# Down-projection row sums: new schedule, one more seven-product turn, and new staging buffers

A Trainium2 kernel in raw Bass, reviewed for correctness before it was run.

## The reference

~~~python
import jax, jax.numpy as jnp
from jax import lax
import numpy as np
D_MODEL = 2048
BATCH = 1
SEQ = 256
DEPTH = 1
N_META = 16
D_ATTN = D_MODEL // 2
N_HEADS_SB = 16
HEAD_DIM_SB = D_ATTN // N_HEADS_SB
D_POOL = D_MODEL // 4
POOL_WINDOWS = (2, 4, 8, 16)
N_POOL_GROUPS = len(POOL_WINDOWS)
POOL_GROUP_DIM = D_POOL // N_POOL_GROUPS
D_CONV = D_MODEL // 4
CONV_WIDTH = 31
D_MIX = D_ATTN + D_POOL + D_CONV
D_IN_PROJ = 3 * D_ATTN + D_POOL + 2 * D_CONV
D_FF = ((8 * D_MODEL + 3 * 256 - 1) // (3 * 256)) * 256
BLOCK_Q = 128
EPS = 1e-6
kernel_name = "hybrid_stickbreak_pool_conformer_trunk"
def rmsnorm(x, g):
    xf = x.astype(jnp.float32)
    y = xf * lax.rsqrt(jnp.mean(xf * xf, axis=-1, keepdims=True) + EPS)
    return (y * g.astype(jnp.float32)).astype(x.dtype)
def layernorm(x, g, b):
    xf = x.astype(jnp.float32)
    mu = jnp.mean(xf, axis=-1, keepdims=True)
    var = jnp.mean(jnp.square(xf - mu), axis=-1, keepdims=True)
    y = (xf - mu) * lax.rsqrt(var + EPS)
    return (y * g.astype(jnp.float32) + b.astype(jnp.float32)).astype(x.dtype)
def stick_breaking_attention(q, k, v):
    b, l, h, dh = q.shape
    pad = (-l) % BLOCK_Q
    padw = ((0, 0), (pad, 0), (0, 0), (0, 0))
    qf = jnp.pad(q.astype(jnp.float32) * (dh ** -0.5), padw)
    kf = jnp.pad(k.astype(jnp.float32), padw)
    vf = jnp.pad(v.astype(jnp.float32), padw)
    lp = l + pad
    n_blocks = lp // BLOCK_Q
    key_pos = jnp.arange(lp) - pad
    def one_block(i):
        q_blk = lax.dynamic_slice_in_dim(qf, i * BLOCK_Q, BLOCK_Q, axis=1)
        q_pos = i * BLOCK_Q + jnp.arange(BLOCK_Q) - pad
        z = jnp.einsum('bqhd,bkhd->bhqk', q_blk, kf)
        mask = (key_pos[None, :] < q_pos[:, None]) & (key_pos[None, :] >= 0)
        log_not_beta = jnp.where(mask, -jax.nn.softplus(z), 0.0)
        later = lax.cumsum(log_not_beta, axis=3, reverse=True) - log_not_beta
        weights = jnp.where(mask, jnp.exp(jax.nn.log_sigmoid(z) + later), 0.0)
        return jnp.einsum('bhqk,bkhd->bqhd', weights, vf)
    out = lax.map(one_block, jnp.arange(n_blocks))
    out = jnp.moveaxis(out, 0, 1).reshape(b, lp, h, dh)[:, pad:]
    return out.astype(v.dtype)
def multiscale_pool(u, w_pool, pool_scale):
    b, l, _ = u.shape
    uf = u.astype(jnp.float32)
    cs = jnp.pad(jnp.cumsum(uf, axis=1), ((0, 0), (1, 0), (0, 0)))
    t = jnp.arange(l)
    groups = []
    for g, w in enumerate(POOL_WINDOWS):
        lo, hi = g * POOL_GROUP_DIM, (g + 1) * POOL_GROUP_DIM
        start = jnp.maximum(t + 1 - w, 0)
        csg = cs[:, :, lo:hi]
        window_sum = csg[:, 1:] - csg[:, start]
        count = (t + 1 - start).astype(jnp.float32)[None, :, None]
        groups.append(window_sum / count - uf[:, :, lo:hi])
    pooled = jnp.stack(groups, axis=2)
    mixed = jnp.einsum('blgc,gcd->blgd', pooled, w_pool.astype(jnp.float32))
    mixed = mixed.reshape(b, l, D_POOL) * pool_scale.astype(jnp.float32)
    return mixed.astype(u.dtype)
def conformer_conv(u_glu, w_dw, b_dw, ln_g, ln_b, w_pw):
    a, gate = jnp.split(u_glu, 2, axis=-1)
    u = a * jax.nn.sigmoid(gate)
    y = lax.conv_general_dilated(
        u, w_dw[:, None, :].astype(u.dtype), window_strides=(1,),
        padding=[(CONV_WIDTH - 1, 0)],
        dimension_numbers=('NWC', 'WIO', 'NWC'),
        feature_group_count=D_CONV) + b_dw
    y = layernorm(y, ln_g, ln_b)
    y = jax.nn.silu(y)
    return y @ w_pw
def setup_inputs(seed: int = 0) -> dict:
    key = jax.random.key(seed)
    ks = jax.random.split(key, 20)
    f32 = jnp.float32
    def nrm(k, shape, scale):
        return jax.random.normal(k, shape, f32) * scale
    def gain(k, shape):
        return 1.0 + 0.05 * jax.random.normal(k, shape, f32)
    return {
        "x": nrm(ks[0], (BATCH, SEQ, D_MODEL), 1.0),
        "meta_tokens": nrm(ks[1], (N_META, D_MODEL), 1.0),
        "pre_mix_g": gain(ks[2], (DEPTH, D_MODEL)),
        "w_in": nrm(ks[3], (DEPTH, D_MODEL, D_IN_PROJ), D_MODEL ** -0.5),
        "w_pool": nrm(ks[4], (DEPTH, N_POOL_GROUPS, POOL_GROUP_DIM, POOL_GROUP_DIM), POOL_GROUP_DIM ** -0.5),
        "pool_scale": gain(ks[5], (DEPTH, D_POOL)),
        "w_dw": nrm(ks[6], (DEPTH, CONV_WIDTH, D_CONV), CONV_WIDTH ** -0.5),
        "b_dw": nrm(ks[7], (DEPTH, D_CONV), 0.02),
        "conv_ln_g": gain(ks[8], (DEPTH, D_CONV)),
        "conv_ln_b": nrm(ks[9], (DEPTH, D_CONV), 0.02),
        "w_pw": nrm(ks[10], (DEPTH, D_CONV, D_CONV), D_CONV ** -0.5),
        "mix_out_g": gain(ks[11], (DEPTH, D_MIX)),
        "w_out": nrm(ks[12], (DEPTH, D_MIX, D_MODEL), D_MIX ** -0.5),
        "post_mix_g": gain(ks[13], (DEPTH, D_MODEL)),
        "pre_ffn_g": gain(ks[14], (DEPTH, D_MODEL)),
        "w_gate": nrm(ks[15], (DEPTH, D_MODEL, D_FF), D_MODEL ** -0.5),
        "w_up": nrm(ks[16], (DEPTH, D_MODEL, D_FF), D_MODEL ** -0.5),
        "w_down": nrm(ks[17], (DEPTH, D_FF, D_MODEL), D_FF ** -0.5),
        "post_ffn_g": gain(ks[18], (DEPTH, D_MODEL)),
    }
def reference(x, meta_tokens, pre_mix_g, w_in, w_pool, pool_scale, w_dw, b_dw,
              conv_ln_g, conv_ln_b, w_pw, mix_out_g, w_out, post_mix_g,
              pre_ffn_g, w_gate, w_up, w_down, post_ffn_g):
    b = x.shape[0]
    meta = jnp.broadcast_to(meta_tokens[None].astype(x.dtype), (b, N_META, D_MODEL))
    h = jnp.concatenate([meta, x], axis=1)
    l = h.shape[1]
    splits = [D_ATTN, 2 * D_ATTN, 3 * D_ATTN, 3 * D_ATTN + D_POOL]
    for i in range(DEPTH):
        u = rmsnorm(h, pre_mix_g[i])
        proj = u @ w_in[i]
        q, k, v, u_pool, u_conv = jnp.split(proj, splits, axis=-1)
        heads = (b, l, N_HEADS_SB, HEAD_DIM_SB)
        o_attn = stick_breaking_attention(q.reshape(heads), k.reshape(heads), v.reshape(heads))
        o_attn = o_attn.reshape(b, l, D_ATTN)
        o_pool = multiscale_pool(u_pool, w_pool[i], pool_scale[i])
        o_conv = conformer_conv(u_conv, w_dw[i], b_dw[i], conv_ln_g[i], conv_ln_b[i], w_pw[i])
        g = mix_out_g[i]
        merged = jnp.concatenate([
            rmsnorm(o_attn, g[:D_ATTN]),
            rmsnorm(o_pool, g[D_ATTN:D_ATTN + D_POOL]),
            rmsnorm(o_conv, g[D_ATTN + D_POOL:]),
        ], axis=-1)
        h = h + rmsnorm(merged @ w_out[i], post_mix_g[i])
        u = rmsnorm(h, pre_ffn_g[i])
        ff = (jax.nn.silu(u @ w_gate[i]) * (u @ w_up[i])) @ w_down[i]
        h = h + rmsnorm(ff, post_ffn_g[i])
    return h[:, N_META:]
_drawn_inputs = setup_inputs
def setup_inputs(seed=0):
    import zlib
    import numpy as np
    out = dict(_drawn_inputs(seed))
    spreads = {}
    factors = {'pool_scale': 2.684, 'b_dw': 3.513, 'conv_ln_b': 7.02}
    for name, (base, spread) in spreads.items():
        noise = np.random.default_rng([zlib.crc32(name.encode()), seed]).standard_normal(out[name].shape)
        drawn = base * np.exp(spread * noise) if base else spread * noise
        out[name] = __import__('jax').numpy.asarray(drawn.astype(out[name].dtype))
    for name, factor in factors.items():
        out[name] = (out[name] * factor).astype(out[name].dtype)
    return out
~~~

## The kernel before

This version passed the check below.

Parts that the change does not touch are left out, as marked.

~~~python
from contextlib import ExitStack
import concourse.bass as bass
from concourse import mybir
F32 = mybir.dt.float32
F32R = mybir.dt.float32r
ALU = mybir.AluOpType
ACT = mybir.ActivationFunctionType
AX = mybir.AxisListType
P = 128
EPS = 1e-6
NEG = -1e30
WSLOTS = 4
CK = 4
BLK = 256
DCOLS = 512
LAG = 3
WARM_LOAD, WARM_SUM, WARM_ROWS, WARM_FFN = 5, 2, 10, 23
def build_trunk(nc, x, meta, pre_mix_g, w_in, w_pool, pool_scale, w_dw, b_dw, conv_ln_g, conv_ln_b, w_pw,
                mix_out_g, w_out, post_mix_g, pre_ffn_g, w_gate, w_up, w_down, post_ffn_g, out):
    _, SEQ, D = x.shape
    META = meta.shape[0]
    TOK = META + SEQ
    NQ = SEQ // P
    KT = D // P
    TAPS, DC = w_dw.shape[1], w_dw.shape[2]
    NPG, PG = w_pool.shape[1], w_pool.shape[2]
    DP = NPG * PG
    DA = D - DP - DC
    DH = 64
    FF = w_gate.shape[2]
    FT = FF // P
    CT = DC // P
    PT = DP // P
    KPAD = 3 * P
    GROUPS = DA // BLK
    HPG = BLK // DH
    assert NQ == 2 and P < TOK - P and TOK <= KPAD and PG == P
    Q_CONV = 0
    Q_POOL = Q_CONV + 4 * CK
    Q_ATT = Q_POOL + 2 * CK
    PER_G = 3 * CK
    Q_OUT = Q_ATT + GROUPS * PER_G
    FIRST = 5
    NOB = D // BLK
    Q_FFN = Q_OUT + NOB * CK
    NFB = FF // BLK
    Q_DOWN = Q_FFN + 2 * CK * NFB
    DN = D // DCOLS
    DCH = FT
    SC = (Q_ATT + PER_G)
    C_POOL, C_A, C_GATE = 3 * DA, 3 * DA + DP, 3 * DA + DP + DC
    def pair_at(n):
        g, h = n // HPG, n % HPG
        if g == GROUPS - 1:
            return Q_OUT + 1 + 4 * (h // 2)
        return SC + PER_G * g + 1 + 4 * (h // 2)
    NH = GROUPS * HPG
    PAIRS = NH // 2
    PAIR_AT = {pair_at(n): n // 2 for n in range(0, NH, 2)}
    SUMS, VALUES, NEAR = 3, 4, 2
    VT_AT = {SC + PER_G * g - 1: g for g in range(GROUPS)}
    Q_TAPS = Q_POOL + CK
    TAP_FROM = 3 * CK
    POOL_AT = Q_POOL + 2 * CK + LAG + 1
    TAP_ORDER = [(w, t) for pair in range(CT // 2) for w in range(TAPS) for t in (2 * pair, 2 * pair + 1)]
    TAPS_AT, n_taps = {}, 0
    for q in range(TAP_FROM, SC + PER_G + 4):
        many = 0 if q in (POOL_AT, POOL_AT + 1, pair_at(2) + SUMS + NEAR - 1) else 1 if q - NEAR in PAIR_AT else 2 if q + 1 - SUMS - NEAR in PAIR_AT else 4
        TAPS_AT[q] = range(n_taps, min(n_taps + many, len(TAP_ORDER)))
        n_taps = TAPS_AT[q].stop
    assert n_taps == len(TAP_ORDER)
    VEC_AT = CK
    HALF, QUART = D // 2, D // 4
    MSEG = P // META
    XBANKS = 6
    PE_MIX = Q_POOL + 12
    PE_SSP = Q_POOL + 16
    PE_LNM = Q_TAPS + TAPS - 1
    PE_LNV = PE_LNM + 4
    PE_PW = PE_LNV + 9
    PE_SSC = PE_PW + 6
    PE_SSA = Q_OUT + 13
    X_AGAIN = Q_OUT + 14
    OUT_K = KT // 2
    SIDE_G = DN_OUT = D // DCOLS
    OUT_G = 2 * DN_OUT
    OC = OUT_K // 2
    KT0 = {True: DA // P, False: 0}
    pool_bank = [0, 5]
    OUT_PIECES = [[slice(0, D // 2), slice(D // 2, D)],
                  [slice(0, D // 2), slice(D // 2, 3 * D // 4), slice(3 * D // 4, 7 * D // 8), slice(7 * D // 8, D)]]
    LAST = 4
    WIDE = 2 * DCOLS
    DW = D // WIDE
    NFG = FF // DCOLS
    NG = NFG + DW
    SEVEN_F, SEVEN_U = (0, 1, 2, 3), (11, 12, 13, 14, 15, 16, 17, 18, 19)
    SUM_AT = {4: 11, 10: 12, 12: 13, 18: 14, 22: 15, 24: 16, 28: 17, 32: 18, 36: 19}
    SUM_NO = {d: i for i, d in enumerate(SUM_AT.values())}
    F_SUM_AT = {10: 0, 12: 1, 13: 2, 14: 3}
    WITH_SPARE, WITH_SLOTS = range(1, 10), range(1, 9)
    ROUND = ["PPPPPPPP"] + ["PZPZPZZP" if g in WITH_SPARE else "PPZPZPZP" for g in range(1, NFG)] + ["PPPPZPPZPPZPPZPZPZPZPP", "PPPZPZPZPZPZPZPZPZPZPP"]
    BEGIN = [Q_FFN + KT * g for g in range(NFG)] + [Q_DOWN + FT * n for n in range(DW)]
    END = Q_DOWN + DW * FT
    def in_turn(g):
        sevens = list(SEVEN_F if g < NFG else SEVEN_U)[:ROUND[g].count("Z")]
        plain = sorted((d for d in range(len(ROUND[g])) if d not in sevens), key=lambda d: g < NFG or d not in SEVEN_U)
        return [(sevens if c == "Z" else plain).pop(0) for c in ROUND[g]]
    TURNS = [in_turn(g) for g in range(NG)]
    SEVENS = [(g, d) for g in range(NG) for d, c in zip(TURNS[g], ROUND[g]) if c == "Z"]
    SEVEN_NO = {gd: z for z, gd in enumerate(SEVENS)}
    SEVENS_TO = [sum(1 for k, _ in SEVENS if k <= g) for g in range(NG)]
    FOLD = [2 * ROUND[g].rindex("Z") + 1 if "Z" in ROUND[g] else -1 for g in range(NG)]
    QUARTERS = [(0, 0), (0, 1), (1, 0), (1, 1)]
    INNER_AT = 5
    FOLDS_F = len(QUARTERS) * (NFG - 1)
    assert DW == 2 and ROUND[NG - 1].endswith("P" * (LAST // 2)) and all(d in SUM_NO for d in SEVEN_U)
    def place_of(q):
        g = max(g for g in range(NG) if BEGIN[g] <= q)
        ch = q - BEGIN[g]
        return g, ch, TURNS[g][ch // 2]
    IN_PRODUCT = {BEGIN[g] + 3: g for g in WITH_SPARE}
    IN_FOLD = {BEGIN[g + 1] + 1: g for g in WITH_SPARE}
    BY_POOL = sorted([*IN_PRODUCT, *IN_FOLD])
    POOL_NO = {q: i for i, q in enumerate(BY_POOL)}
    def lo_by_dve(q):
        return q + 1 - sum(1 for a in BY_POOL if a <= q)
    def buffers_of(z):
        g, d = SEVENS[z]
        return (z - SEVENS_TO[g - 1] + 1) % 2 if g in WITH_SPARE else 0
    def before_in_buffers(z):
        return max((y for y in range(z) if buffers_of(y) == buffers_of(z)), default=None)
    RSLOTS = WSLOTS + 2
    RAW_AT, RAW_BEFORE, RAW_COUNT = {}, {}, {}
    last_in = {r: Q_FFN - WSLOTS + r for r in range(WSLOTS)}
    counts = {r: 16 * (Q_FFN // WSLOTS) if r < WSLOTS else 0 for r in range(RSLOTS)}
    for q in range(Q_FFN, END):
        if q % 2 == 0:
            last_in.update({r: last_in.get(r, -1) for r in range(WSLOTS, RSLOTS)})
            roomy = place_of(q)[0] in WITH_SLOTS
            at = min(range(0, RSLOTS if roomy else WSLOTS, 2), key=lambda r: last_in[r])
        r = at + q % 2
        counts[r] += 32 if place_of(q)[0] < NFG else 16
        RAW_AT[q], RAW_BEFORE[q], RAW_COUNT[q] = r, last_in[r], counts[r]
        last_in[r] = q
    assert Q_FFN % WSLOTS == 0
    def raw_at(q):
        return q % WSLOTS if q < Q_FFN else RAW_AT[q]
    def landed(q):
        return 16 * (q // WSLOTS + 1) if q < Q_FFN else RAW_COUNT[q]
    with ExitStack() as ctx:
        top = [(nc.sbuf_base + 63) // 64 * 64]
        def place(nbytes):
            at = top[0]
            top[0] += nbytes
            return at
        def sb_at(name, shape, dt, at):
            return nc.alloc_sbuf_tensor_at(name, shape, dt, offset=at)
        CE = CK * BLK
        CST = 640
        raw = sb_at("raw", [P, WSLOTS, CE], F32, place(4 * WSLOTS * CE))
        w_hi = sb_at("w_hi", [P, WSLOTS, CE], F32R, place(4 * WSLOTS * CE))
        w_lo = sb_at("w_lo", [P, WSLOTS, CE], F32R, place(4 * WSLOTS * CE))
        a_in = place(4 * KT * 2 * TOK)
        u = sb_at("u", [P, KT, 2, TOK], F32R, a_in)
        uf = sb_at("uf", [P, KT, 2, SEQ], F32R, a_in)
        gmix = sb_at("gmix", [P, D], F32, a_in + 4 * (KT * 2 * TOK - D))
        gbc = sb_at("gbc", [P, D], F32, a_in)
        a_acc, a_sums = a_in + 4 * D, a_in + 4 * D + 4 * NQ * WIDE
        f_acc = [sb_at("f_acc0", [P, NQ, WIDE], F32, a_acc), sb_at("f_acc1", [P, NQ, WIDE], F32, a_sums)]
        IN_U = (a_in + 8 * KT * TOK - a_sums) // (24 * P)
        sums_u = sb_at("sums_u", [P, IN_U, 3, 2, P], F32R, a_sums)
        rows_d = f_acc[0][:, 0, 0:2 * SEQ].rearrange("p (k t) -> p k t", k=2)
        sums_d = f_acc[0][:, 0, 2 * SEQ:2 * SEQ + 4 * P].rearrange("p (s t) -> p s t", s=4)
        a_xt = place(4 * KT * SEQ)
        ysb = sb_at("ysb", [P, NQ, D], F32, a_xt)
        tx = sb_at("tx", [P, 4, DCOLS], F32, a_xt)
        t_lo = sb_at("t_lo", [P, 4, DCOLS], F32R, a_xt)
        t_hi = sb_at("t_hi", [P, 4, DCOLS], F32R, a_xt + 16 * DCOLS)
        a_inner = top[0] + 4 * KT * SEQ + 4 * CST
        a_spare = a_inner + 4 * 4 * max(WITH_SPARE) * 2 * SEQ
        tx2 = sb_at("tx2", [P, 4, DCOLS], F32, a_spare)
        t_lo2 = sb_at("t_lo2", [P, 4, DCOLS], F32R, a_spare)
        t_hi2 = sb_at("t_hi2", [P, 4, DCOLS], F32R, a_spare + 16 * DCOLS)
        sums_of, hi_of, lo_of = (tx, tx2), (t_hi, t_hi2), (t_lo, t_lo2)
        raw_x = sb_at("raw_x", [P, 2, CE], F32, a_inner + 4 * 4 * max(WITH_SLOTS) * 2 * SEQ)
        def raw_of(q):
            r = raw_at(q)
            return raw[:, r, :] if r < WSLOTS else raw_x[:, r - WSLOTS, :]
        def raw_pair(q):
            r = raw_at(q)
            return raw[:, r:r + 2, :] if r < WSLOTS else raw_x[:, :, :]
        rows_u = tx[:, 0, :].rearrange("p (k t) -> p k t", k=2)
        sums_w = tx[:, 1, :].rearrange("p (s t) -> p s t", s=4)
        xs = sb_at("xs", [P, NQ, D], F32, a_xt)
        diag = xs[:, 0, 0:NQ * P].rearrange("p (m t) -> p m t", m=NQ)
        a_y = place(4 * KT * SEQ)
        h2rows = sb_at("h2rows", [P, NQ, D], F32, a_y)
        sums_f = sb_at("sums_f", [P, len(SEVEN_F), 4, 2, P], F32R, a_y)
        gated = [sb_at("gated0", [P, DCOLS], F32, a_in + 4 * KT * 2 * SEQ), sb_at("gated1", [P, DCOLS], F32, a_inner + 4 * FT * 2 * SEQ)]
        assert 4 * DCOLS <= 8 * KT * (TOK - SEQ)
        sums_y = sb_at("sums_y", [P, max(len(SEVEN_U) - IN_U, 1), 3, 2, P], F32R, a_y)
        assert 32 * P * len(SEVEN_F) <= 4 * KT * SEQ and 24 * P * (len(SEVEN_U) - IN_U) <= 4 * KT * SEQ
        side = sb_at("side", [P, KT * SEQ], F32, a_y)
        a_c = place(4 * CST)
        cst = sb_at("cst", [P, CST], F32, a_c)
        cst_r = sb_at("cst_r", [P, CST], F32R, a_c)
        a_ff = place(4 * FT * 2 * SEQ)
        place(4 * DCOLS)
        assert a_inner == a_ff and a_spare + 32 * DCOLS <= a_ff + 4 * FT * 2 * SEQ
        ffn = sb_at("ffn", [P, FT, 2, SEQ], F32R, a_ff)
        AR = (FT - KT) * 2 * SEQ
        arena = sb_at("arena", [P, AR], F32, a_ff + 4 * KT * 2 * SEQ)
        arena_r = sb_at("arena_r", [P, AR], F32R, a_ff + 4 * KT * 2 * SEQ)
        assert top[0] <= nc.sbuf_usable_end
        def carve(tensor, at, *dims):
            n = 1
            for d in dims:
                n *= d
            ap = tensor[:, at:at + n]
            if len(dims) == 2:
                ap = ap.rearrange("p (a b) -> p a b", a=dims[0])
            if len(dims) == 3:
                ap = ap.rearrange("p (a b c) -> p a b c", a=dims[0], b=dims[1])
            return ap, at + n
        ident, c = carve(cst, 0, P)
        ones, c = carve(cst, c, P)
        NV = 3 * KT + PT + 3 * CT
        NB = NV - KT
        vec, c = carve(cst, c, NV)
        dw, c = carve(cst, c, TAPS * CT)
        eps, c = carve(cst, c, 1)
        ss0, c = carve(cst, c, 3)
        ssx, c = carve(cst, c, NQ, 2)
        ident_r, _ = carve(cst_r, c, P)
        blk, c = carve(cst, c, P)
        r0, c = carve(cst, c, 3)
        ssd, c = carve(cst, c, NQ, DN)
        sst, c = carve(cst, c, NQ)
        rd, c = carve(cst, c, NQ)
        ra, c = carve(cst, c, NQ)
        ssy, c = carve(cst, c, NQ, DN)
        ssr, c = carve(cst, c, NQ)
        r1, c = carve(cst, c, NQ)
        ssh, c = carve(cst, c, NQ)
        r2c, c = carve(cst, c, NQ)
        assert c <= CST
        V_PRE, V_MIX, V_FFN = 0, KT, 2 * KT
        V_PS, V_BDW = 3 * KT, 3 * KT + PT
        V_LNG, V_LNB = V_BDW + CT, V_BDW + 2 * CT
        wpw, c = carve(side, 0, CT, DC)
        wpl, c = carve(side, c, NPG, PG)
        sq4, c = carve(side, c, CT, SEQ)
        xmt = sq4[:, 0, :].rearrange("p (k t) -> p k t", k=KT)
        xmg = sq4[:, 1, :].rearrange("p (k t) -> p k t", k=KT)
        acc_o, c = carve(side, c, SEQ)
        sq_o, c = carve(side, c, SEQ)
        assert c <= KT * SEQ
        GP = TAPS - 1
        SM = TOK - META + (TOK - P) + (TOK - 2 * P)
        S0, S1, S2 = 0, TOK - META, TOK - META + TOK - P
        glu, c = carve(arena, 0, CT, GP + TOK)
        xsm = arena[:, c:c + D // MSEG]
        cy, c = carve(arena, c, CT, SEQ)
        mf, c = carve(arena, c, CT, SEQ)
        mask, c = carve(arena, c, SM)
        negtri_r, _ = carve(arena_r, c, P)
        negtri, c = carve(arena, c, P)
        negones_r, _ = carve(arena_r, c, P)
        negones, c = carve(arena, c, P)
        rside, c = carve(arena, c, SEQ)
        qb, kb, vb, vT = [None] * 2, [None] * 2, [None] * 2, [None] * 2
        grow, e = carve(arena, c, P)
        vrow, e = carve(arena, e, P)
        drow, e = carve(arena, e, P)
# ... lines 276 to 305 left out
        ps = ctx.enter_context(nc.psum_tensor("ps", [P, 8, 512], F32))
        def sem(name):
            return ctx.enter_context(nc.semaphore(name))
# ... lines 309 to 356 left out
        def acc_of(m, cols):
            n = cols.start // WIDE
            return f_acc[n][:, m, cols.start - n * WIDE:cols.stop - n * WIDE]
        def quarter(g, m, j):
            return ps[:, 4 * (g % 2) + 2 * j + m, :]
# ... lines 362 to 375 left out
        SCALED = ((1, 0, 12, 16), (2, 1, 6, 10), (3, 1, 10, 16))
# ... lines 377 to 528 left out
        def _(act):
# ... lines 530 to 753 left out
            def silu(b):
                for m in range(NQ):
# ... lines 756 to 761 left out
                    act.wait_ge(f_turned, b)
                    act.activation(gated[m][:, :], quarter(b, m, 0), ACT.Silu, scale=r2c[:, m:m + 1]).then_inc(silu_done, 1)
            def inner_hi(b):
                act.wait_ge(f_turned, b + 1)
                act.copy(ffn[:, 4 * b:4 * b + 4, 0, :],
                         ps[:, 4 * (b % 2) + 2:4 * (b % 2) + 4, :].rearrange("p b (c t) -> p (b c) t", c=2)).then_inc(f_hi, 1)
            def input_sums_hi(i):
                act.wait_ge(s_step, 5 * (i + 1))
                act.wait_ge(h2_kept, 16 * NQ)
                act.wait_ge(h2_sq, NQ)
                act.copy(sums_f[:, i, :, 0, :], sums_w).then_inc(s_hi, 2)
            def first_half_hi(q):
                slot = q % WSLOTS
                act.wait_ge(raw_landed[raw_at(q)], landed(q))
                act.wait_ge(chunks_used, q - WSLOTS + 1)
                act.copy(w_hi[:, slot, 0:DCOLS], raw_of(q)[:, 0:DCOLS]).then_inc(hi_done, 1)
            def weight_sums_hi(z):
                b = buffers_of(z)
                for h in range(2):
                    act.wait_ge(t_made, 3 * z + h + 2)
                    act.copy(hi_of[b][:, 2 * h:2 * h + 2, :], sums_of[b][:, 2 * h:2 * h + 2, :]).then_inc(t_hi_done, 1)
            def row_sums_hi(d):
                i = SUM_NO[d] + len(SEVEN_F)
                act.wait_ge(s_step, 5 * (i + 1))
                if (NFG, d) not in SEVEN_NO:
                    act.wait_ge(chunks_used, Q_DOWN + 2 * TURNS[NFG].index(d) + 1)
                act.copy(three_sums_of(d, 0), sums_d[:, 0:3, :]).then_inc(s_hi, 1)
                act.copy(ffn[:, 2 * d, 0, P:SEQ], sums_d[:, 3, :]).then_inc(s_hi, 1)
            def squares(g, m, j, k):
                if k:
                    act.wait_ge(dsq_done, k)
                c = 2 * (g - NFG) + j
                act.activation(tx[:, 0, :], quarter(g, m, j), ACT.Square,
                               accum_out=ssd[:, m, c:c + 1]).then_inc(dsq_done, 1)
            def first_block_kept(g):
                act.wait_ge(t_used, 4 * SEVENS_TO[g])
                x0 = tx[:, 0, :] if g < NFG else f_acc[g - NFG][:, 0, 0:DCOLS]
                act.copy(x0, sevens_bank(g, 0)).then_inc(x0_kept, 1)
            for q in range(Q_FFN + 10, END + 4):
                if q in IN_FOLD:
                    first_block_kept(IN_FOLD[q])
                if q < END:
                    g, ch, d = place_of(q)
                    z = SEVEN_NO.get((g, d))
                    if z is not None and ch % 2 == 0:
                        first_half_hi(q)
                    elif q in IN_PRODUCT:
                        if g > 1:
                            split(q)
                        silu(g - 1)
                        if g == 1:
                            split(q)
                        weight_sums_hi(z)
                    else:
                        split(q)
                        if z is not None:
                            weight_sums_hi(z)
                    if g == 0 and ch == 10:
                        row_squares(1)
                    if g == 0 and ch == 11:
                        act.wait_ge(h2_sq, NQ)
                        inv_rms(r2c, ssh, D, r2c_done)
                        act.preload_act_table_set("silu_and_others")
                    if 1 <= g <= NFG and ch == 3 and q not in IN_PRODUCT:
                        silu(g - 1)
                    if 1 <= g <= NFG and ch == INNER_AT:
                        inner_hi(g - 1)
                    if g == 0 and ch - 1 in F_SUM_AT:
                        input_sums_hi(F_SUM_AT[ch - 1])
                    if g == NFG and ch - 1 in SUM_AT:
                        row_sums_hi(SUM_AT[ch - 1])
                    if g == NFG and ch == 4:
                        act.preload_act_table_set("natural_log_exp_and_others")
                        act.wait_ge(chunks_used, Q_DOWN)
                        act.dma_start(gbc[:, :], post_ffn_g.to_broadcast([P, D])).then_inc(gbc_landed, 16)
                g, ch, d = place_of(q - 4)
                if ch == FOLD[g] and q not in IN_FOLD:
                    first_block_kept(g)
                if g == NFG and ch == FT - 1:
                    for k, (m, j) in enumerate(QUARTERS):
                        act.wait_ge(fold_done, FOLDS_F + k + 1)
                        squares(g, m, j, k)
            for k, (m, j) in enumerate(QUARTERS):
                if k < len(QUARTERS) - 1:
                    act.wait_ge(fold_done, FOLDS_F + len(QUARTERS) + k + 1)
                else:
                    act.wait_ge(half_made, len(QUARTERS))
                squares(NG - 1, m, j, len(QUARTERS) + k)
                if j == 1:
                    act.wait_ge(sst_done, m + 1)
                    inv_rms(rd[:, m:m + 1], sst[:, m:m + 1], D, rd_done)
        @block.vector
        def _(dve):
            def split_lo(q, slot):
                dve.wait_ge(hi_done, q + 1)
                dve.tensor_tensor(w_lo[:, slot, :], raw_of(q), hi_view(w_hi[:, slot, :]),
                                  ALU.subtract).then_inc(lo_done, 1)
            def split(q):
                split_lo(q, q % WSLOTS)
            for m in range(NQ):
                dve.wait_ge(x_landed[m], 16)
                dve.scalar_tensor_tensor(xs[:, m, 0:HALF], xr[:, m, 0:HALF], 1.0, xr[:, m, 0:HALF], ALU.mult, ALU.mult,
                                         accum_out=ssx[:, m, 0:1]).then_inc(ss_dve, 1)
                dve.wait_ge(ss_dve, 2 * m + 1)
                dve.wait_ge(ss_act, m + 2)
                dve.tensor_tensor(ss0[:, m:m + 1], ssx[:, m, 0:1], ssx[:, m, 1:2], ALU.add).then_inc(ss_dve, 1)
                dve.wait_ge(r0_done, m + 2)
                dve.wait_ge(const_ready, 1)
                dve.tensor_scalar(diag[:, m, :], ident, r0[:, m:m + 1], None, ALU.mult).then_inc(diag_made, 1)
            def input_tiles(kts):
                for kt in kts:
                    dve.wait_ge(u_hi, kt + 1)
                    dve.scalar_tensor_tensor(u[:, kt, 1, META:TOK], x_turned(kt), vec[:, V_PRE + kt:V_PRE + kt + 1],
                                             hi_view(u[:, kt, 0, META:TOK]), ALU.mult, ALU.subtract).then_inc(u_lo, 1)
            dve.wait_ge(half_hi, 1)
            dve.tensor_tensor(w_lo[:, 0, 0:DCOLS], raw[:, 0, 0:DCOLS], hi_view(w_hi[:, 0, 0:DCOLS]),
                              ALU.subtract).then_inc(half_lo, 1)
            input_tiles(range(0, 2))
            dve.wait_ge(hi_done, 1)
            dve.tensor_tensor(w_lo[:, 0, DCOLS:CE], raw[:, 0, DCOLS:CE], hi_view(w_hi[:, 0, DCOLS:CE]),
                              ALU.subtract).then_inc(lo_done, 1)
            input_tiles(range(2, 6))
            split(1)
            input_tiles(range(6, 10))
            split(2)
            input_tiles(range(10, 14))
            split(3)
            input_tiles(range(14, 16))
            mask2 = mask.rearrange("p (a t) -> p a t", a=1).to_broadcast([P, 2, SM])
            def masked(pr):
                dve.wait_ge(z_made, pr + 1)
                dve.tensor_tensor(zm, ps[:, 5:7, 0:SM], mask2, ALU.add).then_inc(zm_done, 1)
            def softplus(pr):
                dve.wait_ge(lg_done, pr + 1)
                dve.scalar_tensor_tensor(sp, zm, 0.0, lg, ALU.max, ALU.add).then_inc(sp_done, 1)
            def softplus_split(pr):
# ... lines 898 to 1075 left out
            def inner_product(b):
# ... lines 1077 to 1080 left out
                for m in range(NQ):
                    dve.wait_ge(silu_done, NQ * b + m + 1)
                    dve.wait_ge(r2c_done, 1)
                    if b:
                        dve.wait_ge(fold_done, len(QUARTERS) * (b - 1) + NQ + m + 1)
                        dve.wait_ge(f_turned, b)
                    dve.scalar_tensor_tensor(gated[m][:, :], quarter(b, m, 1), r2c[:, m:m + 1], gated[m][:, :],
                                             ALU.mult, ALU.mult).then_inc(p_done, 1)
            def inner_lo(b):
# ... lines 1090 to 1144 left out
            def input_sums_lo(i):
                dve.wait_ge(s_step, 5 * (i + 1))
                dve.wait_ge(s_hi, 2 * (i + 1))
                dve.tensor_tensor(sums_f[:, i, :, 1, :], sums_w, hi_view(sums_f[:, i, :, 0, :]),
                                  ALU.subtract).then_inc(s_lo, 2)
            def row_sums(d):
                dve.wait_ge(chunks_used, Q_DOWN)
                dve.wait_ge(f_lo, d // 2 + 1)
                four_sums(SUM_NO[d] + len(SEVEN_F), ffn[:, 2 * d:2 * d + 2, 0, :], ffn[:, 2 * d:2 * d + 2, 1, :], rows_d, sums_d)
            def row_sums_lo(d):
                i = SUM_NO[d] + len(SEVEN_F)
                dve.wait_ge(s_step, 5 * (i + 1))
                dve.wait_ge(s_hi, 2 * (i + 1))
                dve.tensor_tensor(three_sums_of(d, 1), sums_d[:, 0:3, :], hi_view(three_sums_of(d, 0)),
                                  ALU.subtract).then_inc(s_lo, 1)
                dve.tensor_tensor(ffn[:, 2 * d, 1, P:SEQ], sums_d[:, 3, :], hi_view(ffn[:, 2 * d, 0, P:SEQ]),
                                  ALU.subtract).then_inc(s_lo, 1)
            def folded(g, m, j):
                if g < NFG:
                    return tx[:, 2 * m + j, :]
                return f_acc[g - NFG][:, m, j * DCOLS:(j + 1) * DCOLS]
            def fold_sums(g):
                m1, m5, m7, m6 = (sevens_bank(g, k) for k in range(4))
                x0, x1, x2, x3 = (folded(g, m, j) for m, j in QUARTERS)
                dve.wait_ge(t_used, 4 * SEVENS_TO[g])
                dve.wait_ge(x0_kept, g)
                dve.tensor_tensor(x3, m6, x0, ALU.subtract).then_inc(x_step, 1)
                dve.wait_ge(x_step, 4 * g - 3)
                x12 = tx[:, 1:3, :] if g < NFG else f_acc[g - NFG].rearrange("p m (j w) -> p (m j) w", j=2)[:, 1:3, :]
                m57 = ps[:, 4 * ((g + 1) % 2) + 1:4 * ((g + 1) % 2) + 3, :]
                dve.tensor_tensor(x12, m57, x3.rearrange("p (a w) -> p a w", a=1).to_broadcast([P, 2, DCOLS]),
                                  ALU.add).then_inc(x_step, 2)
                dve.wait_ge(x_step, 4 * g - 1)
                dve.tensor_tensor(x3, m5, x2, ALU.add).then_inc(x_step, 1)
            def fold(g, m, j):
                dve.wait_ge(x_step, 4 * g)
                if g < NFG:
                    dve.wait_ge(chunks_used, BEGIN[g + 1])
                dve.tensor_tensor(quarter(g, m, j), quarter(g, m, j), folded(g, m, j),
                                  ALU.subtract if (m, j) == (1, 0) else ALU.add).then_inc(fold_done, 1)
            def fold_up(g):
                dve.tensor_tensor(ps[:, 4 * (g % 2) + 2:4 * (g % 2) + 4, :], ps[:, 4 * (g % 2) + 2:4 * (g % 2) + 4, :],
                                  tx.rearrange("p (m j) w -> p j m w", j=2)[:, 1], ALU.add).then_inc(fold_done, 2)
            def scaled_quarter(g, m, j, k):
                n = g - NFG
                dve.wait_ge(dsq_done, k + 1)
                if n < DW - 1 or (m, j) != QUARTERS[-1]:
                    dve.wait_ge(fold_done, FOLDS_F + k + 1)
                cols = slice(j * DCOLS, (j + 1) * DCOLS)
                dve.tensor_tensor(f_acc[n][:, m, cols], quarter(g, m, j),
                                  gbc[:, n * WIDE + j * DCOLS:n * WIDE + (j + 1) * DCOLS], ALU.mult).then_inc(f_done, 1)
            for q in range(Q_FFN + 10, END + 4):
                if q < END:
                    g, ch, d = place_of(q)
                    z = SEVEN_NO.get((g, d))
                    if q in IN_PRODUCT:
                        weight_sums(q, z)
                    if 1 <= g <= NFG and ch == 3:
                        dve.wait_ge(chunks_used, BEGIN[g])
                        inner_product(g - 1)
                    if z is None and q not in POOL_NO:
                        split(q)
                    elif q in IN_PRODUCT:
                        weight_sums_lo(z)
                    elif z is not None and ch % 2:
                        weight_sums(q, z)
                        split(q)
                        weight_sums_lo(z)
                    if 1 <= g <= NFG and ch == INNER_AT:
                        inner_lo(g - 1)
                    if g == 0 and ch - 1 in F_SUM_AT:
                        input_sums_lo(F_SUM_AT[ch - 1])
                    if g == 0 and ch in F_SUM_AT:
                        input_sums(F_SUM_AT[ch])
                    if g == NFG and ch - 1 in SUM_AT:
                        row_sums_lo(SUM_AT[ch - 1])
                    if g == NFG and ch in SUM_AT:
                        row_sums(SUM_AT[ch])
                g, ch, d = place_of(q - 4)
                if ch == FOLD[g]:
                    fold_sums(g)
                if g == NFG and ch == FT - 1:
                    dve.wait_ge(chunks_used, q - 3)
                    dve.wait_ge(gbc_landed, 16)
                    for m, j in QUARTERS:
                        fold(g, m, j)
                    for k, (m, j) in enumerate(QUARTERS):
                        scaled_quarter(g, m, j, k)
            last_x = f_acc[DW - 1][:, NQ - 1, DCOLS:WIDE]
            dve.wait_ge(x_step, 4 * (NG - 1))
            dve.tensor_copy(t_hi[:, 0, :], last_x).then_inc(x_hi, 1)
            dve.wait_ge(x_hi, 1)
            dve.tensor_tensor(t_lo[:, 3, :], last_x, hi_view(t_hi[:, 0, :]), ALU.subtract).then_inc(x_lo, 1)
            def last_fold(k):
                dve.wait_ge(half_made, k + 1)
                fold(NG - 1, *QUARTERS[k])
            def last_scaled(k):
                scaled_quarter(NG - 1, *QUARTERS[k], len(QUARTERS) + k)
            def token_sum(m):
                dve.wait_ge(dsq_done, len(QUARTERS) + 2 * m + 2)
                dve.tensor_reduce(sst[:, m:m + 1], ssd[:, m, :], AX.X, ALU.add).then_inc(sst_done, 1)
            def residual(m):
                dve.wait_ge(rd_done, m + 1)
                dve.wait_ge(f_done, len(QUARTERS) + 2 * m + 2)
                dve.wait_ge(h2_back[m], 16)
                for piece in OUT_PIECES[m]:
                    dve.scalar_tensor_tensor(acc_of(m, piece), acc_of(m, piece), rd[:, m:m + 1],
                                             h2rows[:, m, piece], ALU.mult, ALU.add).then_inc(res_done, 1)
            last_fold(0)
            last_fold(1)
            last_scaled(0)
            token_sum(0)
            last_scaled(1)
            last_fold(2)
            residual(0)
            last_scaled(2)
            token_sum(1)
            last_scaled(3)
            residual(1)
        @block.tensor
        def _(pe):
            def products(q, slot, kts, rhs, outs, first, last, one_bank):
                pe.wait_ge(lo_done, q + 1)
                for k, kt in enumerate(kts):
                    x_hi, x_lo = rhs(kt)
                    for m in range(2):
                        at = slice(k * BLK + m * P, k * BLK + (m + 1) * P)
                        start = first and k == 0
                        pe.matmul(outs[m], w_hi[:, slot, at], x_hi, start=start and not (one_bank and m), stop=False,
                                  skip_group_check=True)
                        pe.matmul(outs[m], w_hi[:, slot, at], x_lo, start=False, stop=False, skip_group_check=True)
                        mm = pe.matmul(outs[m], w_lo[:, slot, at], x_hi, start=False,
                                       stop=last and k == len(kts) - 1, skip_group_check=True)
                mm.then_inc(chunks_used, 1)
            def pairs(q, slot, kts, fresh, bank, first, last):
                pe.wait_ge(lo_done, q + 1)
                for k, kt in enumerate(kts):
                    if fresh:
                        pe.wait_ge(h2_lo, kt + 1)
                    for m in range(2):
                        at = slice(k * BLK + m * P, k * BLK + (m + 1) * P)
                        pe.matmul(ps[:, bank + m, :].rearrange("p (a t) -> p a t", a=2), w_hi[:, slot, at],
                                  u[:, kt, :, 0:SEQ], start=first and k == 0, stop=False, skip_group_check=True)
# ... lines 1288 to 1338 left out
            LATER = {0: [(1, range(6, 10))], 1: [(1, range(10, 12)), (0, range(12, 14)), (1, range(12, 14))],
# ... lines 1340 to 1581 left out
            def plain_products(q, quarters):
                g, ch, d = place_of(q)
                kt, chs = 2 * d + ch % 2, 2 * len(ROUND[g])
                weights_split(q)
                if g >= NFG:
# ... lines 1587 to 1633 left out
            def turn_inner(b):
                pe.wait_ge(p_done, NQ * (b + 1))
                for m in range(NQ):
                    for t in range(4):
                        at = t % 2 * SEQ + m * P
                        mm = pe.transpose(ps[:, 4 * (b % 2) + 2 + t // 2, at:at + P], gated[m][:, t * P:(t + 1) * P], ident)
                mm.then_inc(f_turned, 1)
            def idle(n):
# ... lines 1642 to 1659 left out
            for g in range(1, NG):
                if g == 1:
                    pe.wait_ge(h2_lo, CK + KT)
                else:
                    pe.wait_ge(x_step, 4 * (g - 1))
                chs = 2 * len(ROUND[g])
                for ch in range(chs if g < NG - 1 else chs - LAST):
                    q = BEGIN[g] + ch
                    if g <= NFG and ch == 2 and g not in WITH_SPARE:
                        turn_inner(g - 1)
                    if (g, TURNS[g][ch // 2]) not in SEVEN_NO:
                        plain_products(q, QUARTERS).then_inc(chunks_used, 1)
                        if g in WITH_SPARE and ch == 4:
                            seven_products(q - 2, 1)
                    elif ch % 2 == 0:
                        seven_products(q, 0 if g in WITH_SPARE and ch == 2 else None)
            late = [(0, 0, FT - LAST, FT - 1), (0, 1, FT - LAST, FT - 1), (0, 0, FT - 1, FT), (0, 1, FT - 1, FT),
                    (1, 0, FT - LAST, FT), (1, 1, FT - LAST, FT)]
# ... lines 1678 to 1687 left out
_INS = ['x', 'meta_tokens', 'pre_mix_g', 'w_in', 'w_pool', 'pool_scale', 'w_dw', 'b_dw', 'conv_ln_g', 'conv_ln_b',
        'w_pw', 'mix_out_g', 'w_out', 'post_mix_g', 'pre_ffn_g', 'w_gate', 'w_up', 'w_down', 'post_ffn_g']
def kernel(**inputs):
# ... lines 1691 to 1695 left out
    for name in _INS:
        a = np.ascontiguousarray(inputs[name])
        arrays[f"in_{name}"] = a
        args.append(nc.dram_tensor(f"in_{name}", a.shape, mybir.dt.from_np(a.dtype), kind="ExternalInput").ap())
    out = nc.dram_tensor("out", inputs["x"].shape, F32, kind="ExternalOutput").ap()
# ... lines 1701 to 1704 left out
~~~

## The change

The change lets the first down-projection pass (g = NFG) run eight of its 22 chunk pairs as seven-product turns instead of seven, by respacing the `Z` turns in `ROUND`. The row sums those turns need are computed earlier, except the one for d = 11, which stays at ch 4. The sum for d = 19, which only the second pass uses, is deferred into that pass by keying `SUM_AT` on `(g, ch)`. Since `f_acc[0]` already holds the first pass's fold by then, the scratch `rows_d` and `sums_d` move to the two `gated` buffers, which the FFN activations no longer need.

~~~diff
--- before.py
+++ after.py
@@ -94,13 +94,14 @@
     DW = D // WIDE
     NFG = FF // DCOLS
     NG = NFG + DW
     SEVEN_F, SEVEN_U = (0, 1, 2, 3), (11, 12, 13, 14, 15, 16, 17, 18, 19)
-    SUM_AT = {4: 11, 10: 12, 12: 13, 18: 14, 22: 15, 24: 16, 28: 17, 32: 18, 36: 19}
+    SUM_AT = {(NFG, 4): 11, (NFG, 7): 12, (NFG, 10): 13, (NFG, 14): 14, (NFG, 16): 15, (NFG, 20): 16, (NFG, 24): 17,
+              (NFG, 28): 18, (NFG + 1, 8): 19}
     SUM_NO = {d: i for i, d in enumerate(SUM_AT.values())}
     F_SUM_AT = {10: 0, 12: 1, 13: 2, 14: 3}
     WITH_SPARE, WITH_SLOTS = range(1, 10), range(1, 9)
-    ROUND = ["PPPPPPPP"] + ["PZPZPZZP" if g in WITH_SPARE else "PPZPZPZP" for g in range(1, NFG)] + ["PPPPZPPZPPZPPZPZPZPZPP", "PPPZPZPZPZPZPZPZPZPZPP"]
+    ROUND = ["PPPPPPPP"] + ["PZPZPZZP" if g in WITH_SPARE else "PPZPZPZP" for g in range(1, NFG)] + ["PPPPZPZPPZPZPZPZPZPZPP", "PPPZPZPZPZPZPZPZPZPZPP"]
     BEGIN = [Q_FFN + KT * g for g in range(NFG)] + [Q_DOWN + FT * n for n in range(DW)]
     END = Q_DOWN + DW * FT
     def in_turn(g):
         sevens = list(SEVEN_F if g < NFG else SEVEN_U)[:ROUND[g].count("Z")]
@@ -169,10 +170,8 @@
         a_acc, a_sums = a_in + 4 * D, a_in + 4 * D + 4 * NQ * WIDE
         f_acc = [sb_at("f_acc0", [P, NQ, WIDE], F32, a_acc), sb_at("f_acc1", [P, NQ, WIDE], F32, a_sums)]
         IN_U = (a_in + 8 * KT * TOK - a_sums) // (24 * P)
         sums_u = sb_at("sums_u", [P, IN_U, 3, 2, P], F32R, a_sums)
-        rows_d = f_acc[0][:, 0, 0:2 * SEQ].rearrange("p (k t) -> p k t", k=2)
-        sums_d = f_acc[0][:, 0, 2 * SEQ:2 * SEQ + 4 * P].rearrange("p (s t) -> p s t", s=4)
         a_xt = place(4 * KT * SEQ)
         ysb = sb_at("ysb", [P, NQ, D], F32, a_xt)
         tx = sb_at("tx", [P, 4, DCOLS], F32, a_xt)
         t_lo = sb_at("t_lo", [P, 4, DCOLS], F32R, a_xt)
@@ -206,8 +205,10 @@
         cst = sb_at("cst", [P, CST], F32, a_c)
         cst_r = sb_at("cst_r", [P, CST], F32R, a_c)
         a_ff = place(4 * FT * 2 * SEQ)
         place(4 * DCOLS)
+        rows_d = gated[0][:, :].rearrange("p (k t) -> p k t", k=2)
+        sums_d = gated[1][:, :].rearrange("p (s t) -> p s t", s=4)
         assert a_inner == a_ff and a_spare + 32 * DCOLS <= a_ff + 4 * FT * 2 * SEQ
         ffn = sb_at("ffn", [P, FT, 2, SEQ], F32R, a_ff)
         AR = (FT - KT) * 2 * SEQ
         arena = sb_at("arena", [P, AR], F32, a_ff + 4 * KT * 2 * SEQ)
@@ -827,10 +828,10 @@
                     if 1 <= g <= NFG and ch == INNER_AT:
                         inner_hi(g - 1)
                     if g == 0 and ch - 1 in F_SUM_AT:
                         input_sums_hi(F_SUM_AT[ch - 1])
-                    if g == NFG and ch - 1 in SUM_AT:
-                        row_sums_hi(SUM_AT[ch - 1])
+                    if (g, ch - 1) in SUM_AT:
+                        row_sums_hi(SUM_AT[g, ch - 1])
                     if g == NFG and ch == 4:
                         act.preload_act_table_set("natural_log_exp_and_others")
                         act.wait_ge(chunks_used, Q_DOWN)
                         act.dma_start(gbc[:, :], post_ffn_g.to_broadcast([P, D])).then_inc(gbc_landed, 16)
@@ -1215,12 +1216,12 @@
                     if g == 0 and ch - 1 in F_SUM_AT:
                         input_sums_lo(F_SUM_AT[ch - 1])
                     if g == 0 and ch in F_SUM_AT:
                         input_sums(F_SUM_AT[ch])
-                    if g == NFG and ch - 1 in SUM_AT:
-                        row_sums_lo(SUM_AT[ch - 1])
-                    if g == NFG and ch in SUM_AT:
-                        row_sums(SUM_AT[ch])
+                    if (g, ch - 1) in SUM_AT:
+                        row_sums_lo(SUM_AT[g, ch - 1])
+                    if (g, ch) in SUM_AT:
+                        row_sums(SUM_AT[g, ch])
                 g, ch, d = place_of(q - 4)
                 if ch == FOLD[g]:
                     fold_sums(g)
                 if g == NFG and ch == FT - 1:
~~~

## The check

The check is the build for the chip, then a run in the instruction-level simulator with its race detector on. The run must end, and the outputs must be finite and agree with the reference within bounds. The ways it can end:

A. it passes
B. a data race: two accesses to the same memory (SBUF, PSUM or DRAM) that nothing orders, a PSUM bank conflict among them
C. a semaphore race: a wait that different increments can meet, or an increment or clear that is not ordered with a wait and can change what the wait sees
D. deadlock or hang: instructions wait on each other for ever, whether the build finds the cycle, the simulator stops, or the run times out
E. NaN or inf turns up in an output or on the way
F. wrong values: finite, but they differ from the reference by more than the check allows
G. a read of memory that was never written or still holds another tile's data, or an access out of bounds
H. the build refuses the kernel: no space, an operand or instruction that the hardware rules do not allow, or a check of the builder such as low-precision accumulation
I. the chip stops the program with an error

## The review, before the run

Sizes: FT = 44, NFG = 11, NG = 13, KT = 16, TOK = 272. The new `ROUND[11]` has `Z` at turns 4, 6, 9, 11, 13, 15, 17 and 19. That is eight turns, d = 11..18. `ROUND[12]` keeps nine, d = 11..19.

**1. `rows_d`/`sums_d` against the last `turn_inner`.** The scratch is now `gated[0]` and `gated[1]`.
- In g = 11, `inner_product(10)` writes both on the Vector engine at ch 3.
- PE then reads both in `turn_inner(10)`, issued before its ch 2 product because 11 is not in `WITH_SPARE`. It signals `f_turned` = 11.
- `(NFG, 4): 11` makes the Vector engine run `row_sums(11)` one chunk after `inner_product(10)`, writing `gated[0]` and then `gated[1]`.
- The shown waits before that write are `dve.wait_ge(chunks_used, Q_DOWN)` and `dve.wait_ge(f_lo, d // 2 + 1)`, which is 6. Both hold before `turn_inner(10)`.
- The ch 4 split waits on `hi_done`. By the pattern in `first_half_hi`, ACT's copy there needs `chunks_used >= q - WSLOTS + 1` = Q_DOWN + 1. That is PE's ch 0, still ahead of the transposes.
- The first wait for `f_turned` 11 is `inner_hi(10)` on ACT at ch 5, with `inner_lo(10)` after it. That is one chunk too late.
- `four_sums` is not shown. It also serves the g = 0 input sums and is unchanged, so it is unlikely to wait for this.

The write-after-read is therefore unordered. With the old scratch in `f_acc[0]`, inside the dead `uf` region, `chunks_used >= Q_DOWN` was enough.

**2. `rows_d` against `sums_u`.**
- `a_sums` = a_in + 16384, and `IN_U` = (34816 − 16384) // 3072 = 6. So `sums_u` fills a_in + 16384..34816 exactly.
- `gated[0]` occupies a_in + 32768..34816. Slot 5 (31744..34816) shares its last two sums, hi and lo, with the new `rows_d`.
- `three_sums_of` is not shown. The size `len(SEVEN_U) - IN_U` of `sums_y` suggests that `sums_u` fills first, giving slot 5 to d = 16.
- Then d = 16 is summed at ch 20 and split at ch 21. `row_sums(17)` overwrites it at ch 24, and PE uses it at turn 15 (ch 30) and again in g = 12.
- Semaphores order these accesses, so this would give finite wrong values at the final comparison, after any race report.
- If `sums_y` filled first, slot 5 would go to d = 19 and be harmless.

**3. Checked and found safe.**
- `gated[1]` has its own `place(4 * DCOLS)` and overlaps nothing.
- The d = 19 sums at (12, 8) come after the fold into `f_acc[0]`, and no longer touch it.
- Every sum precedes its use in g = 11: 4→8, 7→12, 10→18, 14→22, 16→26, 20→30, 24→34, 28→38. In g = 12, d = 19 is summed at ch 8 and used at ch 38.
- `SUM_NO` still runs 0..8 in issue order, so the `s_step`, `s_hi` and `s_lo` targets stay in sequence.
- In g = 11, d = 19 is now the first plain turn. `row_sums_hi` waits for Q_DOWN + 1 before overwriting `ffn[:, 38, 0, P:SEQ]`, which covers ch 0, the reader of tile 38.
- `SEVENS_TO` and `SEVEN_NO` are derived from `ROUND`. `FOLD[11]` stays 39, so fold timing does not move.
- No new wait cycle appears. The hi and lo steps follow one chunk after each sum on both engines, g = 12 included.
- PSUM bank use and shapes are unchanged. Both views hold 512 fp32, the width of `gated`.

The least trusted place is `row_sums(11)` at `(NFG, 4)` writing `gated` with no wait on `f_turned`. The slot 5 overlap comes next.

A 4%, B 68%, C 2%, D 2%, E 1%, F 20%, G 2%, H 1%, I 0%.

Forecast: B.

## The result

The version failed with a data race.

~~~text
RaceCondition: Single-core race (core 0)
WRITE(gated0_70) without proper synchronization with prior op WRITE(gated0_70) which is DVE instruction #852, but this WRITE is only synchronized with DVE instructions through #851.
Prior Instruction I-5228 : DVE TensorScalarPtr wait:S[f_turned]>=10 out=[dt.float32@gated0_70_set:[[512, 128], [1, 512]]] in=[dt.float32@ps_set+1024:[[4096, 128], [1, 512]], dt.float32@cst_74_set+611:[[640, 128], [1, 1]], dt.float32@gated0_70_set:[[512, 128], [1, 512]]] op0=AluOpType.mult reverse0=False op1=AluOpType.mult reverse1=False apply_transpose=False is_tensor_scalar_addr=False is_scalar_tensor_tensor=True is_tensor_tensor_scan=False negate_second_output=False  update:S[p_done]++1
Current Instruction I-5240 : DVE TensorTensor wait:S[f_lo]>=6 out=[dt.float32@gated0_70_set:[[512, 128], [1, 512]]] in=[dt.float32@ffn_76_set+11264:[[22528, 128], [512, 2], [1, 256]], dt.float32@ffn_76_set+11520:[[22528, 128], [512, 2], [1, 256]]] op=AluOpType.add  update:S[s_step]++1
~~~

## The repair

A later version passed the same check. Against the failing version:

~~~diff
--- before.py
+++ after.py
@@ -89,20 +89,20 @@
     pool_bank = [0, 5]
     OUT_PIECES = [[slice(0, D // 2), slice(D // 2, D)],
                   [slice(0, D // 2), slice(D // 2, 3 * D // 4), slice(3 * D // 4, 7 * D // 8), slice(7 * D // 8, D)]]
     LAST = 4
     WIDE = 2 * DCOLS
     DW = D // WIDE
     NFG = FF // DCOLS
     NG = NFG + DW
     SEVEN_F, SEVEN_U = (0, 1, 2, 3), (11, 12, 13, 14, 15, 16, 17, 18, 19)
-    SUM_AT = {(NFG, 4): 11, (NFG, 7): 12, (NFG, 10): 13, (NFG, 14): 14, (NFG, 16): 15, (NFG, 20): 16, (NFG, 24): 17,
-              (NFG, 28): 18, (NFG + 1, 8): 19}
+    SUM_AT = {(NFG, 6): 11, (NFG, 10): 12, (NFG, 14): 13, (NFG, 16): 14, (NFG, 20): 15, (NFG, 24): 16, (NFG, 28): 17,
+              (NFG, 32): 18, (NFG + 1, 8): 19}
     SUM_NO = {d: i for i, d in enumerate(SUM_AT.values())}
     F_SUM_AT = {10: 0, 12: 1, 13: 2, 14: 3}
     WITH_SPARE, WITH_SLOTS = range(1, 10), range(1, 9)
     ROUND = ["PPPPPPPP"] + ["PZPZPZZP" if g in WITH_SPARE else "PPZPZPZP" for g in range(1, NFG)] + ["PPPPZPZPPZPZPZPZPZPZPP", "PPPZPZPZPZPZPZPZPZPZPP"]
     BEGIN = [Q_FFN + KT * g for g in range(NFG)] + [Q_DOWN + FT * n for n in range(DW)]
     END = Q_DOWN + DW * FT
     def in_turn(g):
         sevens = list(SEVEN_F if g < NFG else SEVEN_U)[:ROUND[g].count("Z")]
         plain = sorted((d for d in range(len(ROUND[g])) if d not in sevens), key=lambda d: g < NFG or d not in SEVEN_U)
@@ -163,19 +163,19 @@
         w_hi = sb_at("w_hi", [P, WSLOTS, CE], F32R, place(4 * WSLOTS * CE))
         w_lo = sb_at("w_lo", [P, WSLOTS, CE], F32R, place(4 * WSLOTS * CE))
         a_in = place(4 * KT * 2 * TOK)
         u = sb_at("u", [P, KT, 2, TOK], F32R, a_in)
         uf = sb_at("uf", [P, KT, 2, SEQ], F32R, a_in)
         gmix = sb_at("gmix", [P, D], F32, a_in + 4 * (KT * 2 * TOK - D))
         gbc = sb_at("gbc", [P, D], F32, a_in)
         a_acc, a_sums = a_in + 4 * D, a_in + 4 * D + 4 * NQ * WIDE
         f_acc = [sb_at("f_acc0", [P, NQ, WIDE], F32, a_acc), sb_at("f_acc1", [P, NQ, WIDE], F32, a_sums)]
-        IN_U = (a_in + 8 * KT * TOK - a_sums) // (24 * P)
+        IN_U = (a_in + 8 * KT * SEQ - a_sums) // (24 * P)
         sums_u = sb_at("sums_u", [P, IN_U, 3, 2, P], F32R, a_sums)
         a_xt = place(4 * KT * SEQ)
         ysb = sb_at("ysb", [P, NQ, D], F32, a_xt)
         tx = sb_at("tx", [P, 4, DCOLS], F32, a_xt)
         t_lo = sb_at("t_lo", [P, 4, DCOLS], F32R, a_xt)
         t_hi = sb_at("t_hi", [P, 4, DCOLS], F32R, a_xt + 16 * DCOLS)
         a_inner = top[0] + 4 * KT * SEQ + 4 * CST
         a_spare = a_inner + 4 * 4 * max(WITH_SPARE) * 2 * SEQ
         tx2 = sb_at("tx2", [P, 4, DCOLS], F32, a_spare)
@@ -1145,18 +1145,19 @@
                 four_sums(i, uf[:, 2 * d:2 * d + 2, 0, :], uf[:, 2 * d:2 * d + 2, 1, :], rows_u, sums_w)
             def input_sums_lo(i):
                 dve.wait_ge(s_step, 5 * (i + 1))
                 dve.wait_ge(s_hi, 2 * (i + 1))
                 dve.tensor_tensor(sums_f[:, i, :, 1, :], sums_w, hi_view(sums_f[:, i, :, 0, :]),
                                   ALU.subtract).then_inc(s_lo, 2)
             def row_sums(d):
                 dve.wait_ge(chunks_used, Q_DOWN)
                 dve.wait_ge(f_lo, d // 2 + 1)
+                dve.wait_ge(f_turned, NFG)
                 four_sums(SUM_NO[d] + len(SEVEN_F), ffn[:, 2 * d:2 * d + 2, 0, :], ffn[:, 2 * d:2 * d + 2, 1, :], rows_d, sums_d)
             def row_sums_lo(d):
                 i = SUM_NO[d] + len(SEVEN_F)
                 dve.wait_ge(s_step, 5 * (i + 1))
                 dve.wait_ge(s_hi, 2 * (i + 1))
                 dve.tensor_tensor(three_sums_of(d, 1), sums_d[:, 0:3, :], hi_view(three_sums_of(d, 0)),
                                   ALU.subtract).then_inc(s_lo, 1)
                 dve.tensor_tensor(ffn[:, 2 * d, 1, P:SEQ], sums_d[:, 3, :], hi_view(ffn[:, 2 * d, 0, P:SEQ]),
                                   ALU.subtract).then_inc(s_lo, 1)
~~~

## Which parts matter

Each of these was run through the same check:

- only the part of the repair at lines 98 to 99 (from `SUM_AT = {(NFG, 4): 11, (NFG, 7): 12, (NFG, 10): 13, (NFG, 14): 14, (N`) of the failing version: read memory that it had not written, or went out of bounds ("RuntimeError: Attempt to read data for sbuf tensor sums_u_58 (id: 15) accessed memory that's potentially conflicting with /   - gated0_70 (line 159, ")
- only the part of the repair at lines 172 to 172 (from `IN_U = (a_in + 8 * KT * TOK - a_sums) // (24 * P)`) of the failing version: failed with a data race, as before
- only the part of the repair at lines 1154 to 1154 (from `four_sums(SUM_NO[d] + len(SEVEN_F), ffn[:, 2 * d:2 * d + 2, 0, :], ffn`) of the failing version: read memory that it had not written, or went out of bounds ("RuntimeError: Attempt to read data for sbuf tensor sums_u_58 (id: 15) accessed memory that's potentially conflicting with /   - gated0_70 (line 159, ")
- the repair without its part at lines 98 to 99 (from `SUM_AT = {(NFG, 4): 11, (NFG, 7): 12, (NFG, 10): 13, (NFG, 14): 14, (N`) of the failing version: passed the check
- the repair without its part at lines 172 to 172 (from `IN_U = (a_in + 8 * KT * TOK - a_sums) // (24 * P)`) of the failing version: read memory that it had not written, or went out of bounds ("RuntimeError: Attempt to read data for sbuf tensor sums_u_58 (id: 15) accessed memory that's potentially conflicting with /   - gated0_70 (line 159, ")
- the repair without its part at lines 1154 to 1154 (from `four_sums(SUM_NO[d] + len(SEVEN_F), ffn[:, 2 * d:2 * d + 2, 0, :], ffn`) of the failing version: passed the check

## Why

**The fault.** The change moves the row-sum scratch onto the FFN staging buffers: `rows_d = gated[0][:, :]...` and `sums_d = gated[1][:, :]...`. It also keeps the first row sum at ch 4 of g = NFG, now written `(NFG, 4): 11`. With NFG = 11, this is the order in the Vector engine's code for g = 11:

1. At ch 3, `inner_product(10)` writes `gated[m]`. Each write ends in `.then_inc(p_done, 1)`.
2. The splits for ch 3 and ch 4 follow.
3. At ch 4, `row_sums(11)` runs `four_sums`, whose first add writes `rows_d`, which is `gated[0]`.

The tool names steps 1 and 3. I-5228 waits on `f_turned` >= 10, which is `dve.wait_ge(f_turned, b)` with b = 10, and updates `p_done`. I-5240 waits on `f_lo` >= 6, which is `d // 2 + 1` with d = 11. Its ffn offset 11264 is tile 22, or 2·11.

The race is therefore a write after a write on one engine. `p_done` is waited on by PE in `turn_inner`. Its news can return to the Vector engine through `f_turned` = 11, and no wait before I-5240 asks for that value. The detector thus sees DVE ordered only through #851, while the earlier write is #852.

The same gap leaves PE's transposes of `gated[m]` in `turn_inner(10)` unordered with the new writes. The tool stopped before saying anything about them.

**The cure of the race.** `dve.wait_ge(f_turned, NFG)` closes both gaps. PE waits for `p_done` >= 22 before the transposes and increments `f_turned` on the last of them. PE never waits for the row sum to get there, so the wait adds no cycle.

Moving the first sum to `(NFG, 6)` is an alternative cure. The sum then follows `inner_lo(10)` at ch 5. ACT's `inner_hi(10)` waits for `f_turned` >= 11, and `inner_lo` probably inherits that through `f_hi`, but its body is left out. The runs show that either part is enough once `IN_U` is repaired: the repair without the `SUM_AT` part passed, and so did the repair without the wait.

**A second fault behind it.** `IN_U` has no part in the race: with only that line repaired, the race remains. It is needed all the same.
- Relative to `a_in`, `sums_u` starts at 16384.
- With TOK, `IN_U` = (34816 − 16384) // 3072 = 6, so `sums_u` ends at 34816.
- `gated[0]` occupies 32768..34816, so slot 5 of `sums_u` overlaps the new `rows_d`.
- With SEQ, 16384 // 3072 = 5, so `sums_u` ends at 31744.

In every run that removed the race without this line, the simulator refused a read of `sums_u_58` as conflicting with `gated0_70`. The old version had the same address overlap and passed, with `rows_d` in `f_acc[0]`.

**Not settled.** `three_sums_of` is left out, so which d uses slot 5 is unknown. Whether PE's reads would have been reported next is not run.

## On a chip

The reported write-after-write pair sits on one in-order engine with other Vector work between, so it is unlikely to hurt by itself. The code also leaves PE's transposes of `gated` unordered with the new writes, which could corrupt the last FFN block if PE ran late. The hidden `sums_u` overlap would overwrite stored sums whatever the timing, unless slot 5 belongs to d = 19, which the refused reads speak against. This rests on the code, the address arithmetic and the simulator's messages; nothing was run on a chip.

## The review in hindsight

The forecast was right, and the deciding step was tracing `gated` from `inner_product(10)` at ch 3 to `row_sums(11)` at ch 4 and finding no wait for `f_turned` 11 before `inner_hi(10)` at ch 5. The `f_lo` wait of 6 and the judgement that `four_sums` adds no such wait match the printed instruction.

Two points were off. The review described the hazard only as a write after PE's read. The tool reported `inner_product`'s own write against the row sum's write, both on DVE. The line `.then_inc(p_done, 1)`, with no DVE wait before the row sum that carries it back, would have shown that pair too.

The second suspicion located the real overlap by correct arithmetic, but concluded "Semaphores order these accesses, so this would give finite wrong values at the final comparison". The runs show the simulator refusing the `sums_u` read as conflicting with `gated0`, which is letter G. The review gave G 2% and F 20%. The two names are separate tensors at overlapping addresses, and here the simulator refused a read of `sums_u` bytes that `gated0` had since taken.

## What to carry to other kernels

When scratch moves into a buffer believed to be dead, list that buffer's last writes and last reads and find a wait that covers each of them. A wait that protected the old location need not cover the last accesses to the new one, and program order on the Vector engine did not satisfy the race detector here. Recompute the byte ranges of everything allocated at overlapping offsets as well: an overlap that was harmless with the old lifetimes can break with the new ones, and an earlier failure can hide it.
